# A change to a kernel

A Trainium2 kernel in Tile for eight cores. Each change is traced through the code before it is run; then its result is given, and at the end why.

## The inputs

From the reference program:

~~~python
D_MODEL = 1024
BATCH = 1
SEQ = 256
DEPTH = 4
GRID_W = 64
CTX_LEN = 256
N_MIXERS = 3
N_MLA_LAYERS = (DEPTH + 2) // 3
N_NA_LAYERS = (DEPTH + 1) // 3
N_SWA_LAYERS = DEPTH // 3
D_FF = -(-8 * D_MODEL // (3 * 256)) * 256
NORM_EPS = 1e-6
ROPE_THETA = 10000.0
NEG_INF = -1e30
Q_BLOCK = 128
MLA_HEADS = D_MODEL // 128
MLA_Q_LORA = D_MODEL // 4
MLA_KV_LORA = D_MODEL // 4
MLA_NOPE = 128
MLA_ROPE = 64
MLA_V = 128
NA_HEADS = D_MODEL // 64
NA_HEAD_DIM = 64
NA_WIN_ROWS = 8
NA_WIN_COLS = 16
SWA_HEADS = D_MODEL // 64
SWA_KV_HEADS = SWA_HEADS // 8
SWA_HEAD_DIM = 64
SWA_WINDOW = 128
SWA_BLOCK = 128
kernel_name = "hybrid_mla_na_swa_dit_trunk"
_drawn_inputs = setup_float32
def setup_float32(seed: int = 0) -> dict:
    key = jax.random.key(0)
    keys = iter(jax.random.split(key, 32))
    D = D_MODEL
    def normal(shape, std=1.0):
        return jax.random.normal(next(keys), shape, jnp.float32) * std
    def weight(shape, fan_in, gain=1.0):
        return normal(shape, gain * fan_in ** -0.5)
    def norm_gain(shape):
        return 1.0 + normal(shape, 0.05)
    return {
        "x": normal((BATCH, SEQ, D)),
        "c": normal((BATCH, D)),
        "ctx": normal((BATCH, CTX_LEN, D)),
        "c_ctx": normal((D,)),
        "w_mod": weight((DEPTH, D, 6 * D), D, 0.5),
        "b_mod": normal((DEPTH, 6 * D), 0.02),
        "g_pre_mix": norm_gain((DEPTH, D)),
        "g_post_mix": norm_gain((DEPTH, D)),
        "g_pre_ffn": norm_gain((DEPTH, D)),
        "g_post_ffn": norm_gain((DEPTH, D)),
        "w_ffn_in": weight((DEPTH, D, 2 * D_FF), D),
        "w_ffn_out": weight((DEPTH, D_FF, D), D_FF),
        "mla_w_in": weight((N_MLA_LAYERS, D, MLA_Q_LORA + MLA_KV_LORA + MLA_ROPE), D),
        "mla_g_q": norm_gain((N_MLA_LAYERS, MLA_Q_LORA)),
        "mla_w_uq": weight((N_MLA_LAYERS, MLA_Q_LORA, MLA_HEADS * (MLA_NOPE + MLA_ROPE)), MLA_Q_LORA),
        "mla_g_kv": norm_gain((N_MLA_LAYERS, MLA_KV_LORA)),
        "mla_w_ukv": weight((N_MLA_LAYERS, MLA_KV_LORA, MLA_HEADS * (MLA_NOPE + MLA_V)), MLA_KV_LORA),
        "mla_w_o": weight((N_MLA_LAYERS, MLA_HEADS * MLA_V, D), MLA_HEADS * MLA_V),
        "na_w_qkv": weight((N_NA_LAYERS, D, 3 * NA_HEADS * NA_HEAD_DIM), D),
        "na_rpb": normal((N_NA_LAYERS, NA_HEADS, 2 * NA_WIN_ROWS - 1, 2 * NA_WIN_COLS - 1), 0.1),
        "na_w_o": weight((N_NA_LAYERS, NA_HEADS * NA_HEAD_DIM, D), NA_HEADS * NA_HEAD_DIM),
        "swa_w_qkv": weight((N_SWA_LAYERS, D, (SWA_HEADS + 2 * SWA_KV_HEADS) * SWA_HEAD_DIM), D),
        "swa_sink": normal((N_SWA_LAYERS, SWA_HEADS), 0.5),
        "swa_w_o": weight((N_SWA_LAYERS, SWA_HEADS * SWA_HEAD_DIM, D), SWA_HEADS * SWA_HEAD_DIM),
    }
def setup_float32(seed=0):
    import zlib
    import numpy as np
    out = dict(_drawn_inputs(seed))
    spreads = {}
    factors = {'mla_g_q': 6.902, 'na_rpb': 8.0, 'swa_sink': 24.796}
    for name, (base, spread) in spreads.items():
        noise = np.random.default_rng([zlib.crc32(name.encode()), seed]).standard_normal(out[name].shape)
        drawn = base * np.exp(spread * noise) if base else spread * noise
        out[name] = jnp.asarray(drawn.astype(out[name].dtype))
    for name, factor in factors.items():
        out[name] = (out[name] * factor).astype(out[name].dtype)
    return out
def setup_inputs():
    return {k: jnp.asarray(v).astype(jnp.bfloat16) for k, v in setup_float32(0).items()}
~~~

## The kernel

This version passes the check below.

~~~python
import numpy as np
import ml_dtypes
import concourse.bass as bass
import concourse.tile as tile
from concourse import mybir
BF = mybir.dt.bfloat16
F32 = mybir.dt.float32
AF = mybir.ActivationFunctionType
OP = mybir.AluOpType
AX = mybir.AxisListType
GROUP = [list(range(8))]
ALL = ("core_a", "core_b", "hbm")
EPS = 1e-6
NEG = -1e30
T = 32
FF = 352
def input_shard_spec():
    return {
        "x": (None, ALL, None),
        "ctx": (None, ALL, None),
        "w_ffn_out": (None, ALL, None),
        "mla_w_uq": (None, None, ALL),
        "mla_w_ukv": (None, None, ALL),
        "na_rpb": (None, ALL, None, None),
        "swa_sink": (None, ALL),
    }
def _tables():
    t = np.arange(256)
    inv = 10000.0 ** (-np.arange(16, dtype=np.float64) / 16)
    ang = np.concatenate([(t // 64)[:, None] * inv, (t % 64)[:, None] * inv], axis=-1)
    cos, sin = np.cos(ang).T, np.sin(ang).T
    c2 = np.concatenate([cos, cos], 0)
    s2 = np.concatenate([-sin, sin], 0)
    p = np.arange(128)
    ident = np.eye(128)
    ones = np.ones((128, 128))
    pdup = ((p[:, None] % 64) == (p[None, :] % 64)).astype(np.float64)
    flip = ((p[:, None] // 64 == p[None, :] // 64) & (p[:, None] % 64 == 63 - p[None, :] % 64)).astype(np.float64)
    q = p[:, None]
    k = p[None, :]
    m0 = np.where(k <= q, 0.0, NEG)
    m1 = np.where(k >= q, 0.0, NEG)
    qc = 63 - (p % 64)
    cs = np.clip(qc - 8, 0, 48)
    kc = np.arange(64)
    nam = np.where((kc[None, :] >= cs[:, None]) & (kc[None, :] < cs[:, None] + 16), 0.0, NEG)
    first = np.concatenate([ident, ones, pdup], 1)
    rest = np.concatenate(
        [flip, np.concatenate([c2, s2], 0), np.concatenate([c2, c2], 0), np.concatenate([s2, s2], 0), m0, m1, nam], 1
    )
    ctxcs = np.zeros((128, 256))
    ctxcs[0:64] = 1.0
    cspe = np.concatenate([np.concatenate([c2, s2], 0), ctxcs], 1)
    bf = lambda a: np.ascontiguousarray(a.astype(ml_dtypes.bfloat16))
    return bf(first), bf(rest), bf(cspe)
def kernel(tc, ins, outs):
    nc = tc.nc
    first_np, rest_np, cspe_np = _tables()
    first_d = nc.inline_tensor(first_np, name="tab_first")
    rest_d = nc.inline_tensor(rest_np, name="tab_rest")
    cspe_d = nc.inline_tensor(cspe_np, name="tab_cspe")
    pid = nc.sync.partition_id()
    kv = pid // 4
    nc.scalar.preload_act_table_set("natural_log_exp_and_others")
    from contextlib import ExitStack
    with ExitStack() as es:
        cst = es.enter_context(tc.sbuf_pool(name="cst", bufs=1))
        wmp = es.enter_context(tc.sbuf_pool(name="wmp", bufs=3))
        wfp = es.enter_context(tc.sbuf_pool(name="wfp", bufs=2))
        wop = es.enter_context(tc.sbuf_pool(name="wop", bufs=2))
        wap = es.enter_context(tc.sbuf_pool(name="wap", bufs=1))
        act = es.enter_context(tc.sbuf_pool(name="act", bufs=2))
        big = es.enter_context(tc.psum_pool(name="big", bufs=6))
        stp = es.enter_context(tc.psum_pool(name="stp", bufs=1))
        paced = []
        def dma(out, in_, depth=2):
            d = nc.sync.dma_start(out=out, in_=in_)
            if len(paced) >= depth:
                tc.add_manual_dep(
                    d.ins,
                    paced[-depth].ins.name,
                    mybir.DependencyInfo(mybir.DependencyClass.Sync, mybir.DependencyReason.DATA),
                    reason="pace",
                )
            paced.append(d)
        qdma = nc.scalar.dma_start
        def c_tile(shape, dt, name):
            return cst.tile(shape, dt, name=name, tag=name)
        def a_tile(shape, dt, tag, bufs=None):
            if bufs is None:
                return act.tile(shape, dt, name=tag, tag=tag)
            return act.tile(shape, dt, name=tag, tag=tag, bufs=bufs)
        def bank(dt=F32):
            return big.tile([128, 512] if dt == F32 else [128, 1024], dt, name="bank", tag="bank")
        sm0 = c_tile([16, 128], BF, "sm0")
        sm1 = c_tile([34, 128], BF, "sm1")
        sm2 = c_tile([126, 128], BF, "sm2")
        rows = lambda nm: ins[nm][:, :].rearrange("l (k p) -> (l k) p", p=128)
        qdma(out=sm0[0:8, :], in_=rows("c"))
        qdma(out=sm0[8:16, :], in_=ins["c_ctx"][:].rearrange("(k p) -> k p", p=128))
        tf = c_tile([128, 384], BF, "tf")
        qdma(out=tf[:], in_=first_d[:, :])
        dma(out=sm1[0:2, :], in_=ins["b_mod"][0, 0:2048].rearrange("(m n) -> m n", m=2)[:, bass.ds(pid * 128, 128)], depth=8)
        xin = {"c": c_tile([32, 1024], BF, "xin_c"), "x": c_tile([32, 1024], BF, "xin_x")}
        qdma(out=xin["c"][:], in_=ins["ctx"][0, :, :])
        qdma(out=sm1[2:34, :], in_=rows("g_pre_mix"))
        qdma(out=xin["x"][:], in_=ins["x"][0, :, :])
        ident, ones, pdup = tf[:, 0:128], tf[:, 128:256], tf[:, 256:384]
        wm0 = wmp.tile([128, 8, 2, 128], BF, name="wmod", tag="wmod")
        src0 = ins["w_mod"][0, :, :].rearrange("(k p) n -> p k n", p=128)
        for m in range(2):
            dma(out=wm0[:, :, m, :], in_=src0[:, :, bass.ds(pid * 128 + m * 1024, 128)], depth=8)
        def load_bias():
            for a, nm in enumerate(["mla_g_q", "mla_g_kv"]):
                dma(out=sm2[22 + a * 4 : 26 + a * 4, :], in_=rows(nm), depth=8)
            for a, nm in enumerate(["g_post_mix", "g_pre_ffn", "g_post_ffn"]):
                dma(out=sm2[30 + a * 32 : 62 + a * 32, :], in_=rows(nm), depth=8)
            dma(out=sm2[0:4, :], in_=ins["b_mod"][0, 2048:6144].rearrange("(r m p) -> r m p", m=4, p=128)[bass.ds(pid, 1), :, :].rearrange("r m p -> (r m) p"), depth=8)
            for l in range(1, 4):
                dma(out=sm2[l * 6 - 2 : l * 6 + 4, :], in_=ins["b_mod"][l, :].rearrange("(r m p) -> r m p", m=6, p=128)[bass.ds(pid, 1), :, :].rearrange("r m p -> (r m) p"), depth=8)
        wmod = {}
        def load_wmod(i):
            src = ins["w_mod"][i, :, :].rearrange("(k p) n -> p k n", p=128)
            wmod[i] = []
            base, wid = (2048, 256) if i == 0 else (0, 384)
            for h in range(2):
                w = wmp.tile([128, 8, wid], BF, name="wmod", tag="wmod")
                for kk in range(2):
                    dma(
                        out=w[:, kk * 4 : kk * 4 + 4, :],
                        in_=src[:, kk * 4 : kk * 4 + 4, bass.ds(pid * (2 * wid) + base + h * wid, wid)],
                        depth=4 if i == 0 else 2,
                    )
                wmod[i].append(w)
        tr = c_tile([128, 1216], BF, "tr")
        cs_own = c_tile([128, 2, T], BF, "cs_own")
        mla = []
        def load_wo(src, dp=2):
            w = wop.tile([128, 8, 1024], BF, name="wo", tag="wo")
            src = src.rearrange("(k p) n -> p k n", p=128)
            for kk in range(4):
                dma(out=w[:, kk * 2 : kk * 2 + 2, :], in_=src[:, kk * 2 : kk * 2 + 2, :], depth=dp)
            return w
        def load_mla(j):
            d = {}
            dp = 4 if j == 0 else 2
            d["win"] = wap.tile([128, 8, 576], BF, name="mwin", tag="mwin")
            wsrc = ins["mla_w_in"][j, :, :].rearrange("(k p) n -> p k n", p=128)
            for kk in range(4):
                dma(out=d["win"][:, kk * 2 : kk * 2 + 2, :], in_=wsrc[:, kk * 2 : kk * 2 + 2, :], depth=3 if j == 0 else dp)
            if j == 0:
                load_bias()
                dma(out=cs_own[:], in_=cspe_d[:, :].rearrange("p (s n) -> p s n", s=2)[:, :, bass.ds(pid * T, T)], depth=8)
            d["uq"] = wap.tile([128, 2, 256], BF, name="muq", tag="muq")
            dma(out=d["uq"][:, :, 0:192], in_=ins["mla_w_uq"][j, :, :].rearrange("(k p) n -> p k n", p=128), depth=dp)
            d["ukv"] = wap.tile([128, 2, 256], BF, name="mukv", tag="mukv")
            dma(out=d["ukv"][:], in_=ins["mla_w_ukv"][j, :, :].rearrange("(k p) n -> p k n", p=128), depth=dp)
            if j == 0:
                dma(out=tr[:], in_=rest_d[:, :], depth=dp)
                d["wo"] = load_wo(ins["mla_w_o"][j, :, :], dp)
            d["wpe"] = wap.tile([128, 8, 128], BF, name="mwpe", tag="mwpe")
            mla.append(d)
        def derive_mla(j):
            d = mla[j]
            cp = nc.vector.tensor_copy if j else nc.scalar.copy
            cp(d["wpe"][:, :, 0:64], d["win"][:, :, 512:576])
            cp(d["wpe"][:, :, 64:96], d["win"][:, :, 544:576])
            cp(d["wpe"][:, :, 96:128], d["win"][:, :, 512:544])
        def derive_uq(j):
            d = mla[j]
            nc.vector.tensor_copy(d["uq"][:, :, 192:224], d["uq"][:, :, 160:192])
            nc.vector.tensor_copy(d["uq"][:, :, 224:256], d["uq"][:, :, 128:160])
        ffn = []
        def load_ffn(i):
            dp = 3 if i == 0 else 2
            w = wfp.tile([128, 8, 2, FF], BF, name="fin", tag="fin")
            src = ins["w_ffn_in"][i, :, :].rearrange("(k p) (g n) -> p k g n", p=128, g=2)
            for g in range(2):
                for kk in range(2):
                    dma(out=w[:, kk * 4 : kk * 4 + 4, g, :], in_=src[:, kk * 4 : kk * 4 + 4, g, bass.ds(pid * FF, FF)], depth=dp)
            wo = wfp.tile([128, 3, 1024], BF, name="fout", tag="fout")
            for kk in range(2):
                dma(out=wo[:, kk, :], in_=ins["w_ffn_out"][i, kk * 128 : kk * 128 + 128, :], depth=dp)
            dma(out=wo[0:96, 2, :], in_=ins["w_ffn_out"][i, 256:352, :], depth=dp)
            ffn.append((w, wo))
        load_mla(0)
        load_wmod(0)
        flip = tr[:, 0:128]
        csx = tr[:, 128:384]
        c2t = tr[:, 384:640]
        s2t = tr[:, 640:896]
        m0, m1 = tr[:, 896:1024], tr[:, 1024:1152]
        nam = tr[:, 1152:1216]
        csc = c_tile([128, 1], F32, "csc")
        nc.vector.memset(csc[0:64, :], 1.0)
        nc.vector.memset(csc[64:128, :], 0.0)
        epsb = c_tile([128, 1], F32, "epsb")
        nc.vector.memset(epsb[:], EPS)
        load_ffn(0)
        load_wmod(1)
        naw = c_tile([128, 8, 3, 128], BF, "naw")
        nsrc = ins["na_w_qkv"][0, :, :].rearrange("(k p) (j n) -> p k j n", p=128, j=3)
        for j in range(3):
            for kk in range(2):
                dma(out=naw[:, kk * 4 : kk * 4 + 4, j, :], in_=nsrc[:, kk * 4 : kk * 4 + 4, j, bass.ds(pid * 128, 128)])
        nawo = load_wo(ins["na_w_o"][0, :, :])
        braw = c_tile([128, 2, 2, 256], BF, "braw")
        rpb = ins["na_rpb"]
        for h in range(2):
            for qr in range(4):
                src = bass.AP(rpb[:].tensor, h * 465 + (7 - qr) * 31 - 48, [[1, 64], [31, 4], [1, 64]])
                a = qr % 2
                dma(out=braw[a * 64 : a * 64 + 64, h, qr // 2, :].rearrange("p (r c) -> p r c", r=4), in_=src)
        load_ffn(1)
        load_wmod(2)
        sww = c_tile([128, 8, 4, 128], BF, "sww")
        swv = c_tile([128, 8, 64], BF, "swv")
        ssrc = ins["swa_w_qkv"][0, :, :].rearrange("(k p) n -> p k n", p=128)
        dma(out=sww[:, :, 0, :], in_=ssrc[:, :, bass.ds(pid * 128, 128)])
        dma(out=sww[:, :, 2, 0:64], in_=ssrc[:, :, bass.ds(kv * 64 + 1024, 64)])
        dma(out=swv[:], in_=ssrc[:, :, bass.ds(kv * 64 + 1152, 64)])
        swo = load_wo(ins["swa_w_o"][0, :, :])
        sinkr = c_tile([128, 2], BF, "sinkr")
        dma(out=sinkr[:], in_=ins["swa_sink"][:, :].partition_broadcast(128) if False else bass.AP(ins["swa_sink"][:].tensor, 0, [[0, 128], [1, 2]]))
        load_ffn(2)
        load_wmod(3)
        load_mla(1)
        mla[1]["wo"] = load_wo(ins["mla_w_o"][1, :, :])
        load_ffn(3)
        bias = c_tile([128, 2, 2, 256], BF, "bias")
        sinkp = c_tile([128, 2], F32, "sinkp")
        nsink = c_tile([128, 2], F32, "nsink")
        def derive_na():
            for h in range(2):
                for qt in range(2):
                    v = lambda t: t[:, h, qt, :].rearrange("p (r c) -> p r c", r=4)
                    nc.vector.scalar_tensor_tensor(
                        out=v(bias), in0=v(braw), scalar=8.0, in1=nam.unsqueeze(1).broadcast_to([128, 4, 64]), op0=OP.mult, op1=OP.add
                    )
        def derive_swa():
            qv = sww[:, :, 0, :].rearrange("p k (h s d) -> p k h s d", h=2, s=2)
            qs = sww[:, :, 1, :].rearrange("p k (h s d) -> p k h s d", h=2, s=2)
            for s in range(2):
                for h in range(2):
                    nc.vector.tensor_copy(qs[:, :, h, s, :], qv[:, :, h, 1 - s, :])
            nc.vector.tensor_copy(sww[:, :, 2, 64:128], sww[:, :, 2, 0:64])
            for h in range(2):
                for s in range(2):
                    nc.vector.tensor_copy(
                        sww[:, :, 3, h * 64 + s * 32 : h * 64 + s * 32 + 32], sww[:, :, 2, (1 - s) * 32 : (1 - s) * 32 + 32]
                    )
            nc.vector.tensor_copy(sinkp[:], sinkr[:])
            nc.vector.tensor_scalar(out=nsink[:], in0=sinkr[:], scalar1=-1.0, scalar2=None, op0=OP.mult)
        ps = bank(BF)
        nc.tensor.transpose(ps[:, 0:16], sm0[:, :], ident[0:16, 0:16])
        smT0 = c_tile([128, 16], F32, "smT0")
        nc.vector.tensor_copy(smT0[:], ps[:, 0:16])
        esc = c_tile([128, 16], F32, "esc")
        nc.scalar.activation(esc[:], smT0[:], AF.Exp, scale=-1.0)
        nc.vector.tensor_scalar(out=esc[:], in0=esc[:], scalar1=1e18, scalar2=1.0, op0=OP.min, op1=OP.add)
        nc.vector.reciprocal(esc[:], esc[:])
        sc = c_tile([128, 8, 2], BF, "sc")
        nc.vector.tensor_tensor(
            out=sc[:].rearrange("p k s -> p s k"),
            in0=esc[:].rearrange("p (s k) -> p s k", s=2),
            in1=smT0[:].rearrange("p (s k) -> p s k", s=2),
            op=OP.mult,
        )
        res = {}
        for n in "cx":
            res[n] = c_tile([128, 8, T], F32, f"res_{n}")
        def tokens_in(n):
            psx = bank(BF)
            for k in range(8):
                nc.tensor.transpose(psx[:, k * 32 : k * 32 + 32], xin[n][:, k * 128 : k * 128 + 128], ident[0:32, 0:32])
            nc.vector.tensor_copy(res[n][:].rearrange("p k t -> p (k t)"), psx[:, 0:256])
        smT1 = c_tile([128, 34], F32, "smT1")
        ps = bank(BF)
        nc.tensor.transpose(ps[:, 0:34], sm1[:, :], ident[0:34, 0:34])
        nc.vector.tensor_copy(smT1[:], ps[:, 0:34])
        smT2 = c_tile([128, 126], F32, "smT2")
        def small2():
            ps = bank(BF)
            nc.tensor.transpose(ps[:, 0:126], sm2[:, :], ident[0:126, 0:126])
            nc.vector.tensor_copy(smT2[:], ps[:, 0:126])
        def gain(a, i):
            c0 = 2 if a == 0 else 30 + (a - 1) * 32
            return (smT1 if a == 0 else smT2)[:, c0 + i * 8 : c0 + i * 8 + 8]
        vec = [None] * 4
        stb = stp.tile([128, 512], F32, name="st", tag="st")
        stx = {"x": stb[:, 0:256], "c": stb[:, 256:512]}
        idle = stp.tile([128, 512], F32, name="idle", tag="idle")
        def warm(us):
            for _ in range(int(us / 0.107)):
                nc.tensor.matmul(idle[:, 0:256], ident, tf[:, 0:256], start=True, stop=True)
        def mod_part(i, part, ws, bsrc, cols, nm):
            ps = bank()[:, 0 : nm * 2]
            for m in range(nm):
                for k in range(8):
                    nc.tensor.matmul(ps[:, m * 2 : m * 2 + 2], ws(k, m), sc[:, k, :], start=k == 0, stop=k == 7)
            mt = a_tile([128, 6, 2], F32, "modtx")
            nc.vector.tensor_tensor(
                out=mt[:, 0:nm, :],
                in0=ps.rearrange("p (m s) -> p m s", s=2),
                in1=bsrc[:, cols : cols + nm].unsqueeze(2).broadcast_to([128, nm, 2]),
                op=OP.add,
            )
            M = c_tile([128, 8, nm * 2], F32, f"mods{i}{part}")
            with tc.collective(replica_groups=GROUP, shared_outs=[M[:]], sems=1, stream="m") as cc:
                (recv,) = cc.sems
                inc = cc.remote_dma_broadcast_einops(
                    M[:], mt[:, 0:nm, :].rearrange("p m s -> p (m s)"), remote_sem=recv, repeat="R p f -> S p R f"
                )
                cc.wait_inc(recv, inc, acquire=[M[:]])
            return M
        bc = lambda ap: ap.unsqueeze(2).broadcast_to([128, 8, T])
        def mod_vecs(i, mv, which):
            g = lambda a: gain(a, i).unsqueeze(2).broadcast_to([128, 8, 2])
            V = c_tile([128, len(which), 8, 2], F32, f"vec{i}{which}")
            d = vec[i] if vec[i] is not None else {"x": {}, "c": {}}
            for q, w in enumerate(which):
                m, ga, nm = {"A": (1, 0, "Am"), "G": (2, 1, "Gm"), "F": (4, 2, "Af"), "H": (5, 3, "Gf")}[w]
                if w in "AF":
                    nc.vector.scalar_tensor_tensor(out=V[:, q], in0=mv(m), scalar=1.0, in1=g(ga), op0=OP.add, op1=OP.mult)
                else:
                    nc.vector.tensor_tensor(out=V[:, q], in0=mv(m), in1=g(ga), op=OP.mult)
                for s, n in enumerate("xc"):
                    d[n][nm] = bc(V[:, q, :, s])
            for w, m, nm in (("A", 0, "Bm"), ("F", 3, "Bf")):
                if w in which:
                    B = c_tile([128, 8, 2], BF, f"sh{i}{w}")
                    nc.vector.tensor_copy(B[:], mv(m))
                    for s, n in enumerate("xc"):
                        d[n][nm] = bc(B[:, :, s])
            vec[i] = d
        def mods0a():
            M = mod_part(0, "a", lambda k, m: wm0[:, k, m, :], smT1, 0, 2)
            mod_vecs(0, lambda m: M[:].rearrange("p r (m s) -> p m r s", s=2)[:, m], "A")
        def mods0b():
            M = mod_part(0, "b", lambda k, m: wmod[0][m // 2][:, k, m % 2 * 128 : m % 2 * 128 + 128], smT2, 0, 4)
            v = M[:].rearrange("p r (m s) -> p (r m) s", s=2).rearrange("p (j k) s -> p j k s", j=4)
            mod_vecs(0, lambda m: v[:, m - 2], "GFH")
        def mods(i):
            M = mod_part(i, "", lambda k, m: wmod[i][m // 3][:, k, m % 3 * 128 : m % 3 * 128 + 128], smT2, i * 6 - 2, 6)
            v = M[:].rearrange("p r (m s) -> p (r m) s", s=2).rearrange("p (j k) s -> p j k s", j=6)
            mod_vecs(i, lambda m: v[:, m], "AGFH")
        def rstd_of(n, sq, tag):
            q = stq[n] = 1 - stq.get(n, 0)
            st = stx[n][:, q * 32 : 32 + q * 32]
            for b in range(8):
                nc.tensor.matmul(st, ones, sq[:, b, :], start=b == 0, stop=b == 7)
            lr = a_tile([128, T], F32, f"l{tag}")
            r = a_tile([128, T], BF, tag)
            nc.scalar.activation(lr[:], st, AF.Ln, scale=1.0 / 1024.0, bias=epsb[:, 0:1])
            nc.scalar.activation(r[:], lr[:], AF.Exp, scale=-0.5)
            return r
        stq = {}
        def prenorm(n, A, B, first=False):
            sq = a_tile([128, 8, T], BF, f"sq_{n}")
            nc.scalar.activation(sq[:], res[n][:], AF.Square)
            y = a_tile([128, 8, T], BF, f"y_{n}", 1)
            rb = lambda r: r[:].unsqueeze(1).broadcast_to([128, 8, T])
            if first:
                r = rstd_of(n, sq, f"r_{n}")
                nc.vector.tensor_tensor(out=y[:], in0=res[n][:], in1=rb(r), op=OP.mult)
                yield 0.3, 3.0
                yield "need", "mods0a"
                nc.vector.tensor_tensor(out=y[:], in0=y[:], in1=A(), op=OP.mult)
            else:
                nc.vector.tensor_tensor(out=y[:], in0=res[n][:], in1=A(), op=OP.mult)
                r = rstd_of(n, sq, f"r_{n}")
                nc.vector.tensor_tensor(out=y[:], in0=y[:], in1=rb(r), op=OP.mult)
            h = a_tile([128, 8, T], BF, f"h_{n}", 1)
            mark[1] = nc.vector.tensor_tensor(out=h[:], in0=y[:], in1=B(), op=OP.add)
            return h
        def gather(n, src, f):
            ev = a_tile([128, 8, f], BF, f"ev_{n}", 1)
            with tc.collective(replica_groups=GROUP, shared_outs=[ev[:]], sems=1, stream=n) as cc:
                (recv,) = cc.sems
                inc = cc.remote_dma_broadcast_einops(ev[:], src, remote_sem=recv, repeat="R p f -> S p R f")
                cc.wait_inc(recv, inc, acquire=[ev[:]])
            return ev
        def exchange(n, tx):
            rx = a_tile([128, 8, 256], BF, f"rx_{n}", 1)
            with tc.collective(replica_groups=GROUP, shared_outs=[rx[:]], sems=1, stream=n) as cc:
                (recv,) = cc.sems
                inc = cc.remote_dma_broadcast_einops(rx[:], tx[:], remote_sem=recv, rearrange="R p S f -> S p R f")
                cc.wait_inc(recv, inc, acquire=[rx[:]])
            return rx
        def heads_out(n, oT, wo):
            rx = a_tile([128, 8, T], BF, f"ra_{n}", 1)
            with tc.collective(replica_groups=GROUP, shared_outs=[rx[:]], sems=1, stream=n) as cc:
                (recv,) = cc.sems
                inc = cc.remote_dma_broadcast_einops(
                    rx[:], oT[:].rearrange("p (s t) -> p s t", s=8), remote_sem=recv, rearrange="R p S f -> S p R f"
                )
                cc.wait_inc(recv, inc, acquire=[rx[:]])
            def mm(o, u):
                for f in range(4):
                    fb = u * 4 + f
                    for r in range(8):
                        nc.tensor.matmul(
                            o[:, f * T : f * T + T], wo[:, r, fb * 128 : fb * 128 + 128], rx[:, r, :], start=r == 0, stop=r == 7
                        )
            yield 0.1, 2.0
            return mm
        def outproj(n, kt):
            tx = a_tile([128, 8, 256], BF, f"tx_{n}", 1)
            txv = tx[:].rearrange("p s (f t) -> p f s t", f=8)
            L = len(kt)
            groups = [(0, 1), (2, 3), (4, 5), (6,), (7,)]
            banks = [None] * 5
            def mm(g, ks, f):
                if banks[g] is None:
                    banks[g] = bank()
                fb = groups[g][f]
                for i in ks:
                    w, a = kt[i]
                    nc.tensor.matmul(
                        banks[g][:, f * 256 : f * 256 + 256], w[:, fb * 128 : fb * 128 + 128], a, start=i == 0, stop=i == L - 1
                    )
            if L > 1:
                for g in range(2):
                    mm(g, range(L - 1), 0)
            for g, fbs in enumerate(groups):
                for f in range(len(fbs)):
                    mm(g, range(L - 1, L) if L > 1 and g < 2 and f == 0 else range(L), f)
                w = len(fbs)
                src = banks[g][:, 0 : w * 256].rearrange("p (f s t) -> p f s t", f=w, s=8)
                dst = txv[:, fbs[0] : fbs[0] + w]
                if g % 2 == 0:
                    nc.scalar.copy(dst, src)
                else:
                    nc.vector.tensor_copy(dst, src)
                if g == 1:
                    yield 0.107 * 4 * L, 0.0
            rx = exchange(n, tx)
            yield 0.1 * 4 * L, 2.9
            def mm(o, u):
                for r in range(8):
                    nc.tensor.matmul(o[:, 0:128], ident, rx[:, r, u * 128 : u * 128 + 128], start=r == 0, stop=r == 7)
            return mm
        def residual(n, mm, G):
            sq = a_tile([128, 8, T], BF, f"sq_{n}")
            t1 = a_tile([128, 8, T], BF, f"t1_{n}", 1)
            o = [bank(), bank()]
            for u in range(2):
                mm(o[u], u)
            for u in range(2):
                fs = slice(u * 4, u * 4 + 4)
                ov = o[u][:, 0:128].rearrange("p (f t) -> p f t", f=4)
                if u == 0:
                    nc.scalar.activation(sq[:, fs], ov, AF.Square)
                nc.vector.tensor_tensor(out=t1[:, fs], in0=ov, in1=G[:, fs], op=OP.mult)
                if u == 1:
                    nc.scalar.activation(sq[:, fs], ov, AF.Square)
            yield 0.85, 0.7
            r = rstd_of(n, sq, f"r_{n}")
            nc.vector.tensor_tensor(out=t1[:], in0=t1[:], in1=r[:].unsqueeze(1).broadcast_to([128, 8, T]), op=OP.mult)
            mark[0] = nc.vector.tensor_tensor(out=res[n][:], in0=res[n][:], in1=t1[:], op=OP.add)
            yield 0.25, 1.8
        def ffn_block(n, i, ev):
            w, wo = ffn[i]
            hv = ev[:].rearrange("p r (f t) -> p f r t", f=8)
            kt = []
            gs = [None] * 3
            pu = None
            for g, m in ((0, 0), (0, 1), (0, 2), (1, 0), (1, 1), (1, 2)):
                sz = 128 if m < 2 else 96
                ps = bank()[0:sz, 0:256]
                for k in range(8):
                    nc.tensor.matmul(ps, w[:, k, g, m * 128 : m * 128 + sz], hv[:, k], start=k == 0, stop=k == 7)
                if g == 0:
                    e = a_tile([128, 256], F32, f"e_{n}")
                    nc.scalar.activation(e[0:sz, :], ps, AF.Exp, scale=-1.0)
                    nc.vector.tensor_scalar(out=e[0:sz, :], in0=e[0:sz, :], scalar1=1e18, scalar2=1.0, op0=OP.min, op1=OP.add)
                    nc.scalar.activation(e[0:sz, :], e[0:sz, :], AF.Ln)
                    nc.scalar.activation(e[0:sz, :], e[0:sz, :], AF.Exp, scale=-1.0)
                    gt = a_tile([128, 256], BF, f"gs{m}_{n}", 1)
                    nc.vector.tensor_tensor(out=gt[0:sz, :], in0=ps, in1=e[0:sz, :], op=OP.mult)
                    gs[m] = gt
                else:
                    h = a_tile([128, 256], BF, f"hf{m}_{n}", 1)
                    nc.vector.tensor_tensor(out=h[0:sz, :], in0=ps, in1=gs[m][0:sz, :], op=OP.mult)
                    kt.append((wo[0:sz, m, :], h[0:sz, :]))
                yield 0.86, 0.0
            return (yield from outproj(n, kt))
        def softmax(n, S, nk, scale, sink=None):
            u = smi[0] = (smi[0] + 1) % 4
            nm = a_tile([128, 1], F32, f"nm{u}_{n}")
            nc.vector.reduce_max(nm[:], S[:, 0 : nk * 128], axis=AX.X)
            if sink is None:
                nc.vector.tensor_scalar(out=nm[:], in0=nm[:], scalar1=-scale, scalar2=None, op0=OP.mult)
            else:
                nc.vector.tensor_scalar(out=nm[:], in0=nm[:], scalar1=-scale, scalar2=nsink[:, sink : sink + 1], op0=OP.mult, op1=OP.min)
            P = a_tile([128, nk * 128], BF, f"P_{n}", 4)
            sm = a_tile([128, 1], F32, f"sm{u}_{n}")
            nc.scalar.activation(P[:, 0 : nk * 128], S[:, 0 : nk * 128], AF.Exp, scale=scale, bias=nm[:], accum_out=sm[:])
            if sink is not None:
                ek = a_tile([128, 1], F32, f"ek{u}_{n}")
                nc.scalar.activation(ek[:], nm[:], AF.Exp, bias=sinkp[:, sink : sink + 1])
                nc.vector.tensor_tensor(out=sm[:], in0=sm[:], in1=ek[:], op=OP.add)
            nc.vector.reciprocal(sm[:], sm[:])
            nc.vector.tensor_scalar(out=P[:, 0 : nk * 128], in0=P[:, 0 : nk * 128], scalar1=sm[:], scalar2=None, op0=OP.mult)
            return P
        smi = [0]
        def transP(P, nk, PT, qt, e):
            pt = bank(BF)
            for k in range(nk):
                nc.tensor.transpose(pt[:, k * 128 : k * 128 + 128], P[:, k * 128 : k * 128 + 128], ident)
            o, i_ = PT[:, 0:nk, qt * 128 : qt * 128 + 128], pt[:, 0 : nk * 128].rearrange("p (k q) -> p k q", k=nk)
            if e:
                nc.scalar.copy(o, i_)
            else:
                nc.vector.tensor_copy(o, i_)
        mk = {}
        def mla_lat(n, j, h):
            d = mla[j]
            si = "xc".index(n)
            pv = bank()[:, 0 : 5 * T].rearrange("p (m t) -> p m t", m=5)
            for m in range(5):
                for k in range(8):
                    w = d["win"][:, k, m * 128 : m * 128 + 128] if m < 4 else d["wpe"][:, k, :]
                    nc.tensor.matmul(pv[:, m, :], w, h[:, k, :], start=k == 0, stop=k == 7)
            if n == "c" and j == 0:
                small2()
            sq = a_tile([128, 4, T], BF, f"sl_{n}")
            nc.scalar.activation(sq[:], pv[:, 0:4, :], AF.Square)
            pe = a_tile([128, T], BF, f"pe_{n}")
            nc.vector.tensor_tensor(out=pe[:], in0=pv[:, 4, :], in1=cs_own[:, si, :], op=OP.mult)
            t2 = a_tile([128, 4, T], BF, f"t2_{n}")
            for a in range(2):
                gq = smT2[:, 22 + a * 4 + j * 2 : 24 + a * 4 + j * 2].unsqueeze(2).broadcast_to([128, 2, T])
                nc.vector.tensor_tensor(out=t2[:, a * 2 : a * 2 + 2, :], in0=pv[:, a * 2 : a * 2 + 2, :], in1=gq, op=OP.mult)
            yield 1.1, 0.4
            st = stx[n][:, 64:128].rearrange("p (a t) -> p a t", a=2)
            for a in range(2):
                for b in range(2):
                    nc.tensor.matmul(st[:, a, :], ones, sq[:, a * 2 + b, :], start=b == 0, stop=b == 1)
            r = a_tile([128, 2, T], F32, f"rl_{n}")
            nc.scalar.activation(r[:], st, AF.Ln, scale=1.0 / 256.0, bias=epsb[:, 0:1])
            nc.scalar.activation(r[:], r[:], AF.Exp, scale=-0.5)
            tl = a_tile([128, 5, T], BF, f"tl_{n}")
            pd = stx[n][:, 128:160]
            nc.tensor.matmul(pd, pdup, pe[:], start=True, stop=True)
            nc.vector.tensor_copy(tl[:, 4, :], pd)
            for a in range(2):
                tm = nc.vector.tensor_tensor(
                    out=tl[:, a * 2 : a * 2 + 2, :],
                    in0=t2[:, a * 2 : a * 2 + 2, :],
                    in1=r[:, a, :].unsqueeze(1).broadcast_to([128, 2, T]),
                    op=OP.mult,
                )
            ev = gather(n, tl[:].rearrange("p m t -> p (m t)"), 5 * T)
            if n == "c" and j == 0:
                with tc.issue_after(tm.ins):
                    derive_uq(0)
            yield 0.2, 3.0
            return ev
        def mla_kv(n, j, ev):
            d = mla[j]
            L = ev[:].rearrange("p r (m t) -> p m r t", m=5)
            kn = a_tile([128, 256], BF, f"kn_{n}", 1)
            kp = a_tile([128, 256], BF, f"kp_{n}", 1)
            vv = a_tile([128, 2, 128], BF, f"vv_{n}", 1)
            kvl = a_tile([128, 2, 256], BF, f"kvl_{n}", 1)
            nc.vector.tensor_copy(kvl[:].rearrange("p k (r t) -> p k r t", r=8), L[:, 2:4])
            nc.gpsimd.tensor_copy(kp[:].rearrange("p (r t) -> p r t", r=8), L[:, 4])
            ps = bank()
            for k in range(2):
                nc.tensor.matmul(ps[:, 0:256], d["ukv"][:, k, 0:128], L[:, 2 + k], start=k == 0, stop=k == 1)
            for tt in range(2):
                for k in range(2):
                    nc.tensor.matmul(
                        ps[:, 256 + tt * 128 : 384 + tt * 128],
                        kvl[:, k, tt * 128 : tt * 128 + 128],
                        d["ukv"][:, k, 128:256],
                        start=k == 0,
                        stop=k == 1,
                    )
            nc.scalar.copy(kn[:], ps[:, 0:256])
            nc.scalar.copy(vv[:].rearrange("p t v -> p (t v)"), ps[:, 256:512])
            mk[n] = (kn, kp, vv)
            yield 0.4, 0.0
        def mla_attn(n, j, ev):
            d = mla[j]
            L = ev[:].rearrange("p r (m t) -> p m r t", m=5)
            ps = bank()
            for k in range(2):
                nc.tensor.matmul(ps[:, 0:256], d["uq"][:, k, 0:128], L[:, k], start=k == 0, stop=k == 1)
            ps2 = bank()
            for k in range(2):
                nc.tensor.matmul(ps2[:, 0:256], d["uq"][:, k, 128:256], L[:, k], start=k == 0, stop=k == 1)
            qn = a_tile([128, 256], BF, f"qn_{n}", 1)
            qp = a_tile([128, 256], BF, f"qp_{n}", 1)
            nc.scalar.copy(qn[:], ps[:, 0:256])
            if n == "x":
                nc.vector.tensor_tensor(out=qp[:], in0=ps2[:, 0:256], in1=csx, op=OP.mult)
            else:
                nc.vector.tensor_scalar(out=qp[:], in0=ps2[:, 0:256], scalar1=csc[:, 0:1], scalar2=None, op0=OP.mult)
            yield 0.4, 0.0
            if not (n == "c" and False):
                yield from mla_kv(n, j, ev)
                events[("kv", n, j * 3)] = 0
            yield 0.0, 0.5
            srcs = ["c", "x"] if n == "x" else ["c"]
            if n == "x":
                yield "need", ("kv", "c", j * 3)
            nk = 2 * len(srcs)
            PT = a_tile([128, nk, 256], BF, f"PT0_{n}", 1)
            Ps = []
            for qt in range(2):
                S = bank()
                for i, s in enumerate(srcs):
                    kn, kp, _ = mk[s]
                    nc.tensor.matmul(S[:, i * 256 : i * 256 + 256], qn[:, qt * 128 : qt * 128 + 128], kn[:], start=True, stop=False)
                    nc.tensor.matmul(S[:, i * 256 : i * 256 + 256], qp[:, qt * 128 : qt * 128 + 128], kp[:], start=False, stop=True)
                Ps.append(softmax(n, S, nk, 192.0 ** -0.5))
            yield 0.2 * nk, 1.4
            for qt in range(2):
                transP(Ps[qt], nk, PT, qt, qt % 2)
                yield 0.06 * nk, 0.3
            po = bank()
            for k in range(nk):
                vv = mk[srcs[k // 2]][2]
                nc.tensor.matmul(po[:, 0:256], vv[:, k % 2, :], PT[:, k, :], start=k == 0, stop=k == nk - 1)
            oT = a_tile([128, 256], BF, f"oT_{n}", 1)
            nc.scalar.copy(oT[:], po[:, 0:256])
            yield 0.1 * nk, 0.0
            return (yield from heads_out(n, oT, d["wo"]))
        def heads2(n, qT, kvs, vd, wo, extra=None, sinks=False):
            nk = 2 * len(kvs)
            oT = a_tile([128, 256], BF, f"oT_{n}", 1)
            Ps = {}
            for h in range(2):
                hp = slice(h * 64, h * 64 + 64)
                for qt in range(2):
                    S = bank()
                    for i, (kT, _) in enumerate(kvs):
                        segs = extra(i, h, qt) if extra is not None else [(0, 256, None)]
                        for lo, hi, ad in segs:
                            reg = S[:, i * 256 + lo : i * 256 + hi]
                            nc.tensor.matmul(reg, qT[hp, qt * 128 : qt * 128 + 128], kT[hp, lo:hi], start=True, stop=ad is None)
                            if ad is not None:
                                nc.tensor.matmul(reg, ad[0], ad[1], start=False, stop=True)
                    Ps[h, qt] = softmax(n, S, nk, 0.125, sink=h if sinks else None)
                yield 0.12 * nk, 0.0 if h == 0 else 0.8
            po = bank()
            for h in range(2):
                hp = slice(h * 64, h * 64 + 64)
                PT = a_tile([128, nk, 256], BF, f"PT{h}_{n}", 1)
                for qt in range(2):
                    transP(Ps[h, qt], nk, PT, qt, qt % 2)
                    yield 0.06 * nk, 0.4
                for k in range(nk):
                    V = kvs[k // 2][1]
                    lhs = V[:, k % 2, h * 64 : h * 64 + 64] if vd == 128 else V[:, k % 2, :]
                    nc.tensor.matmul(po[hp, 0:256], lhs, PT[:, k, :], start=k == 0, stop=k == nk - 1)
            nc.scalar.copy(oT[:], po[:, 0:256])
            yield 0.1 * nk, 0.0
            return (yield from heads_out(n, oT, wo))
        nak = {}
        def proj(hv, w):
            ps = bank()
            for k in range(8):
                nc.tensor.matmul(ps[:, 0:256], w(k), hv[:, k], start=k == 0, stop=k == 7)
            return ps
        def flat(n, ev):
            hc = a_tile([128, 8, 256], BF, "hc", 1)
            src = ev[:].rearrange("p r (f t) -> p f r t", f=8)
            for q in range(2):
                nc.vector.tensor_copy(hc[:, q * 4 : q * 4 + 4, :].rearrange("p f (r t) -> p f r t", r=8), src[:, q * 4 : q * 4 + 4])
            return hc
        def vproj(n, hc, w, vd):
            ps = bank()
            V = a_tile([128, 2, vd], BF, f"V_{n}", 1)
            for tt in range(2):
                for k in range(8):
                    nc.tensor.matmul(
                        ps[:, tt * vd : tt * vd + vd], hc[:, k, tt * 128 : tt * 128 + 128], w(k), start=k == 0, stop=k == 7
                    )
            nc.scalar.copy(V[:].rearrange("p t v -> p (t v)"), ps[:, 0 : 2 * vd])
            return V
        def na_block(n, ev):
            hv = ev[:].rearrange("p r (f t) -> p f r t", f=8)
            hc = flat(n, ev)
            qk = [None, None]
            for j in (1, 0):
                ps = proj(hv, lambda k: naw[:, k, j, :])
                t = a_tile([128, 256], BF, f"qk{j}_{n}", 1)
                if j:
                    nc.vector.tensor_copy(t[:], ps[:, 0:256])
                else:
                    nc.scalar.copy(t[:], ps[:, 0:256])
                qk[j] = t
                yield 0.86, 0.0
            V = vproj(n, hc, lambda k: naw[:, k, 2, :], 128)
            nak[n] = (qk[1], V)
            events[("kv", n, 1)] = 0
            yield 1.0, 0.0
            if n == "x":
                yield "need", ("kv", "c", 1)
                kvs = [nak["c"], nak["x"]]
                extra = lambda i, h, qt: [(0, 256, (flip, bias[:, h, qt, :]) if i == 1 else None)]
            else:
                kvs, extra = [nak["c"]], None
            return (yield from heads2(n, qk[0], kvs, 128, nawo, extra))
        swk = {}
        def swa_block(n, ev):
            hv = ev[:].rearrange("p r (f t) -> p f r t", f=8)
            hc = flat(n, ev)
            qk = [None, None]
            for j in (1, 0):
                t = a_tile([128, 256], BF, f"qk{j}_{n}", 1)
                ps = proj(hv, lambda k: sww[:, k, j * 2, :])
                if n == "c":
                    if j:
                        nc.vector.tensor_copy(t[:], ps[:, 0:256])
                    else:
                        nc.scalar.copy(t[:], ps[:, 0:256])
                else:
                    for k in range(8):
                        nc.tensor.matmul(ps[:, 256:512], sww[:, k, j * 2 + 1, :], hv[:, k], start=k == 0, stop=k == 7)
                    ta = a_tile([128, 256], F32, "ropa", 1)
                    tb = a_tile([128, 256], F32, "ropb", 1)
                    nc.vector.tensor_tensor(out=ta[:], in0=ps[:, 0:256], in1=c2t, op=OP.mult)
                    nc.vector.tensor_tensor(out=tb[:], in0=ps[:, 256:512], in1=s2t, op=OP.mult)
                    nc.vector.tensor_tensor(out=t[:], in0=ta[:], in1=tb[:], op=OP.add)
                qk[j] = t
                yield 0.86 if n == "c" else 1.7, 0.0
            V = vproj(n, hc, lambda k: swv[:, k, :], 64)
            swk[n] = (qk[1], V)
            events[("kv", n, 2)] = 0
            yield 0.6, 0.0
            if n == "x":
                yield "need", ("kv", "c", 2)
                kvs = [swk["c"], swk["x"]]
                def extra(i, h, qt):
                    if i == 0:
                        return [(0, 256, None)]
                    if qt == 0:
                        return [(0, 128, None), (128, 256, (ident, m0))]
                    return [(0, 128, (ident, m1)), (128, 256, None)]
            else:
                kvs, extra = [swk["c"]], None
            return (yield from heads2(n, qk[0], kvs, 64, swo, extra, sinks=True))
        events = {}
        def mix_in(n, i):
            yield "need", ("mods", i)
            h = yield from prenorm(n, lambda: vec[i][n]["Am"], lambda: vec[i][n]["Bm"], first=i == 0)
            if i in (0, 3):
                yield 0.25, 1.5
                return (yield from mla_lat(n, i // 3, h))
            ev = gather(n, h[:].rearrange("p f t -> p (f t)"), 256)
            if n == "c" and i == 2:
                with tc.issue_after(mark[1].ins):
                    derive_swa()
            yield 0.25, 3.9
            return ev
        def mix(n, i, ev):
            if i in (0, 3):
                return mla_attn(n, i // 3, ev)
            return na_block(n, ev) if i == 1 else swa_block(n, ev)
        def layer(n, i, ev):
            rx = yield from mix(n, i, ev)
            yield "need", ("gates", i)
            yield from residual(n, rx, vec[i][n]["Gm"])
            h = yield from prenorm(n, lambda: vec[i][n]["Af"], lambda: vec[i][n]["Bf"])
            ev = gather(n, h[:].rearrange("p f t -> p (f t)"), 256)
            yield 0.25, 3.9
            if n == "c":
                events[("ffn", i)] = 0
            rx = yield from ffn_block(n, i, ev)
            yield from residual(n, rx, vec[i][n]["Gf"])
            with tc.issue_after(mark[0].ins):
                if n == "x" and i == 0:
                    derive_na()
                elif n == "c" and i == 1:
                    derive_mla(1)
                    derive_uq(1)
        def stream(n):
            if n == "x":
                yield 0.0, 3.0
            tokens_in(n)
            yield 0.2, 0.5
            for i in range(4):
                ev = yield from mix_in(n, i)
                if n == "c" and i == 3:
                    yield from mla_kv(n, 1, ev)
                    events[("kv", n, 3)] = 0
                    return
                yield from layer(n, i, ev)
        mark = [None, None]
        def side():
            yield 0.0, 0.1
            mods0a()
            events["mods0a"] = events[("mods", 0)] = 0
            derive_mla(0)
            yield 0.5, 13.0
            mods0b()
            events[("gates", 0)] = 0
            yield 0.8, 1.0
            for i in range(1, 4):
                yield "need", ("ffn", i - 1)
                yield 0.0, 3.0
                mods(i)
                events[("mods", i)] = events[("gates", i)] = 0
                yield 1.3, 0.0
        def merge(gens, order):
            clock = 0.0
            ready = {n: 0.0 for n in gens}
            block = {n: None for n in gens}
            while gens:
                for n in gens:
                    if block[n] is not None and block[n] in events:
                        ready[n] = max(ready[n], events[block[n]])
                        block[n] = None
                live = [n for n in order if n in gens and block[n] is None]
                now = [n for n in live if ready[n] <= clock]
                n = now[0] if now else min(live, key=lambda q: ready[q])
                if ready[n] - clock > 0.4 and clock > 5.0:
                    warm((ready[n] - clock) * 0.7)
                clock = max(clock, ready[n])
                try:
                    a, b = next(gens[n])
                except StopIteration:
                    del gens[n]
                    continue
                if a == "need":
                    block[n] = b
                    continue
                clock += a * 1.22
                ready[n] = clock + b
                for k in events:
                    if events[k] == 0:
                        events[k] = clock
        with tc.manual_schedule(engines={mybir.EngineType.PE}):
            merge({"m": side(), "c": stream("c"), "x": stream("x")}, "mcx")
        rb = a_tile([128, 8, T], BF, "rb")
        nc.vector.tensor_copy(rb[:], res["x"][:])
        pz = bank(BF)
        for fb in range(8):
            q, b = fb // 2, fb % 2
            nc.tensor.transpose(pz[q * 32 : q * 32 + 32, b * 128 : b * 128 + 128], rb[:, fb, :], ident, tile_position=(0, q * 32))
        ot = a_tile([128, 256], BF, "ot")
        nc.vector.tensor_copy(ot[:], pz[:, 0:256])
        ev = gather("x", ot[:], 256)
        for q in range(4):
            dst = outs[0][0, :, :].rearrange("(r t) n -> t r n", t=T)
            (nc.sync if q % 2 else nc.scalar).dma_start(out=dst[:, :, q * 256 : q * 256 + 256], in_=ev[q * 32 : q * 32 + 32, :, :])
~~~

## The check

Each version is built for the chip and then run in the instruction-level simulator with its race detector on. The run must end, and the outputs must be finite and agree with the reference within bounds. A version can fail by a data race, a semaphore race, a deadlock, NaN or inf, wrong values, a read of memory that it has not written, or a refusal by the build. The simulator fills memory that was never written with NaN and refuses most reads of bytes that still belong to an earlier tile. Tile gives a tile its slot at its first write; tiles of one tag take their slots in the order in which the code first writes them, while other ready work may be reordered; a deadlock over slots is found when the kernel is built.

## Change 1, to the kernel above

~~~diff
--- before.py
+++ after.py
@@ -517,6 +517,8 @@
         def mla_lat(n, j, h):
             d = mla[j]
             si = "xc".index(n)
+            if j:
+                yield "need", "mla1"
             pv = bank()[:, 0 : 5 * T].rearrange("p (m t) -> p m t", m=5)
             for m in range(5):
                 for k in range(8):
@@ -707,6 +709,7 @@
             return (yield from heads2(n, qk[0], kvs, 128, nawo, extra))
         swk = {}
         def swa_block(n, ev):
+            yield "need", "swa"
             hv = ev[:].rearrange("p r (f t) -> p f r t", f=8)
             hc = flat(n, ev)
             qk = [None, None]
@@ -755,6 +758,7 @@
             if n == "c" and i == 2:
                 with tc.issue_after(mark[1].ins):
                     derive_swa()
+                events["swa"] = 0
             yield 0.25, 3.9
             return ev
         def mix(n, i, ev):
@@ -778,9 +782,10 @@
                 elif n == "c" and i == 1:
                     derive_mla(1)
                     derive_uq(1)
+                    events["mla1"] = 0
         def stream(n):
             if n == "x":
-                yield 0.0, 3.0
+                yield 0.0, 2.0
             tokens_in(n)
             yield 0.2, 0.5
             for i in range(4):
@@ -835,7 +840,7 @@
                     if events[k] == 0:
                         events[k] = clock
         with tc.manual_schedule(engines={mybir.EngineType.PE}):
-            merge({"m": side(), "c": stream("c"), "x": stream("x")}, "mcx")
+            merge({"m": side(), "c": stream("c"), "x": stream("x")}, "mxc")
         rb = a_tile([128, 8, T], BF, "rb")
         nc.vector.tensor_copy(rb[:], res["x"][:])
         pz = bank(BF)
~~~

### Trace

1. Hunks in order.
 - `mla_lat` gains `yield "need", "mla1"` for j=1, ahead of `bank()`.
 - `swa_block` gains `yield "need", "swa"`, ahead of `flat`.
 - `mix_in` sets `events["swa"]` after `derive_swa()`.
 - `layer` sets `events["mla1"]` after `derive_mla(1)` and `derive_uq(1)`.
 - Stream x's initial delay goes from 3.0 to 2.0.
 - `merge` order becomes "mxc". This changes trace order, PE order and first-write order of the shared tags (`bank`, `hc`, `modtx`). No shape or semaphore is edited.

2. Some writes sit in c's code only: `small2()` in `mla_lat` (c, j=0) fills `smT2`, and `derive_uq(0)` fills `uq[:, :, 192:256]`. Does x now read either first? Running `merge`:
 - m to 0.1; x to 2.0; c tokens, clock 0.244, c ready 0.744.
 - m runs `mods0a` and `derive_mla(0)`: clock 0.854, m ready 13.854.
 - c prenorm: clock 1.22, ready 4.22.
 - x tokens at 2.0, ready 2.744; x prenorm: clock 3.11, ready 6.11.
 - c finishes its norm at 4.22: clock 4.525, ready 4.525+1.5 = 6.025.
 
 c at 6.025 beats x at 6.11, so c's `mla_lat` with `small2()` comes first, by 0.085. x still has its own norm step, then enters `mla_lat` at 9.172. The margin is safe because these are fixed constants.

3. `derive_uq(0)` is traced at 7.767. x's `mla_attn` starts at about 14.83, after c's `mla_kv` (event near 12.13). x's read of `uq[:, k, 128:256]` therefore follows its writer, and `need ("kv","c",0)` holds at 16.4.

4. `hc` has one slot shared by c and x. `flat` writes it, two yields pass, then `vproj` reads it. If x entered after c's `flat` and before c's `vproj`, x's `vproj` on PE would wait for a slot that c's later PE work frees. Does x, now preferred, enter that window? Continuing:
 - c residual at 19.741, x residual at 23.388; c's ffn gather ready 28.63, x's ready 31.435.
 - c runs three ffn steps to 31.778, then x takes over. m runs `mods(1)`, ending 34.413.
 - x ends its ffn and outproj at 42.689, ready 45.589. c ends its outproj at about 50.21, ready 53.109.
 - x: `derive_na`, then mix_in(1) at 50.545, ready 54.750. c residual at 53.109, clock 54.146, ready 54.846.
 - x at 54.750 runs `flat`, two projections and `vproj` with 0.0 delays, to 58.068, then blocks on `("kv","c",1)`.
 - c gathers at about 60.2 and runs `flat` at 64.378 through `vproj`, to 67.696, while x stays blocked.
 
 The intervals do not cross in layer 1; the order is x, then c.

5. Layer 2, same question. x heads_out at 72.965, c after it. x's ffn and outproj run from 83.471 to 92.796. c's ffn starts there and sets `("ffn",1)` at 93.845; `mods(2)` ends 98.566. x gathers at 100.97, ready 105.174, and blocks on "swa". c ends layer 1 at 112.096, passes mix_in(2), and "swa" is set at 112.401. c is not ready until 116.301. x runs `flat` to `vproj` until 117.281, c only afterwards. No crossing here either.

6. Does x read `sww`, `sinkp` or `nsink` before `derive_swa`? The need precedes every use, and the event is set after the derive lines. For `wpe` and `uq` of j=1, "mla1" is set after both derives. c itself finds "mla1" present. A value of 0 left in `events` still passes the test `block[n] in events`.

7. Could `merge` empty `live`? x blocked leaves c live; m waits for c's ffn events; c waits for `("mods",i)`, which m sets. In layer 3 c ends after setting `("kv","c",3)`, which releases x. No cycle.

8. Weight slots: `wmod` has three. Layer 3's second tile waits for `mods(2)`, at 98.566, ahead of `derive_mla(1)` at 112.096, which needs the `mwin` load queued behind it. `mwpe` and `muq` of j=0 have had all readers traced by then. `fin`/`fout` of layer 2 wait for both layer-0 ffns, done by about 50.2. No DMA waits on PE work that waits on that DMA.

9. PSUM: x and c can trace eight S banks over six slots, but each is released by `softmax` on DVE and ACT, not by later PE work. `po` holds one bank per stream. In `stb` each group's matmuls are contiguous, so one `start` cannot cut another open sum, the danger the Trainium skill's PSUM page describes.

10. `mark[0]` may be x's when c derives; that instruction is already traced, so the edge points backward. The riskiest access is x's `smT2` read, closed by c's 6.025 against x's 6.11; next is `hc`, closed by the "kv" and "swa" needs and the clock. No fault has been found, so a pass is the forecast.

Verdict before the run: it passes the check (chance of passing: 84 in 100).

### Result

The version passed the check.

## Why change 1 passed

A near version read memory that it had not written, or went out of bounds:

~~~text
concourse.bass_interp.WorkerFailure: Worker process crashed during simulation: 1 (exit code 1), 2 (exit code 1), 3 (exit code 1), 5 (exit code 1), 6 (exit code 1), 7 (exit code 1), 8 (exit code 1)
Worker 1 raised RuntimeError: Attempt to read data for sbuf tensor sww_227 (id: 35) accessed memory that's partially uninitialized
(The other workers' errors are in this exception's `raised`, and on stderr.)
~~~

From that version to this one:

~~~diff
--- before.py
+++ after.py
@@ -518,4 +518,6 @@
             d = mla[j]
             si = "xc".index(n)
+            if j:
+                yield "need", "mla1"
             pv = bank()[:, 0 : 5 * T].rearrange("p (m t) -> p m t", m=5)
             for m in range(5):
@@ -708,4 +710,5 @@
         swk = {}
         def swa_block(n, ev):
+            yield "need", "swa"
             hv = ev[:].rearrange("p r (f t) -> p f r t", f=8)
             hc = flat(n, ev)
@@ -756,4 +759,5 @@
                 with tc.issue_after(mark[1].ins):
                     derive_swa()
+                events["swa"] = 0
             yield 0.25, 3.9
             return ev
@@ -779,7 +783,8 @@
                     derive_mla(1)
                     derive_uq(1)
+                    events["mla1"] = 0
         def stream(n):
             if n == "x":
-                yield 0.0, 3.0
+                yield 0.0, 2.0
             tokens_in(n)
             yield 0.2, 0.5
~~~

The likeliest place to break was x reading `sww` before c's code had traced `derive_swa`. That function alone fills `sww[:, :, 1, :]`, `sww[:, :, 3, :]` and `sww[:, :, 2, 64:128]`. With "mxc", x runs ahead: recounted, x is ready for layer 2 near 105.18, while c calls `derive_swa` near 112.1. Dependencies follow the order in which the code is traced, so a read traced before its write gets no edge to it.

`yield "need", "swa"` stands before every `sww` use in `swa_block`, and `events["swa"] = 0` follows `derive_swa()`. x is therefore held until c has traced the writes, and Tile then orders the reads behind them.

The near version already has "mxc" but lacks both lines, and starts x at 3.0. Its message names `sww` as "partially uninitialized". Likely the read is x's first projection, j=1, of `sww[:, k, 2, :]`, whose upper half is a derived copy; the message does not name the instruction. The rule comes from the code's trace order and this message.

The near version is the original kernel with "mxc" in place of "mcx" and nothing else changed. So x's start at 3.0 did not protect these reads; in the original, "mcx", which prefers c, kept the order with no event behind it. "mla1" is meant to guard the c-derived `wpe` and `uq` in the same manner, but c sets it before "swa", so here it never holds x; a version without only that guard was not run.

On a chip. No chip run of this version is shown, and a pass in the simulator leaves that open.

The trace in hindsight. Step 6 decided it: "The need precedes every use, and the event is set after the derive lines." Step 5 shows x really did arrive first and had to wait.

Step 10 is false where it says the `smT2` read is "closed by c's 6.025 against x's 6.11". 6.11 is only when x becomes ready for its norm step, which it resumes at 7.367; it enters `mla_lat` at 9.172, as step 2 itself has, so the margin is 3.147, not the 0.085 that step 2 gives.

Step 1 is false where it lists `modtx` among the shared tags whose first-write order changes: only `mod_part` writes it, and `side()` alone calls that, in a fixed order.

The recounted clocks otherwise agree to within about 0.003. The pass settles, for the simulator, the doubts over `hc` slots, weight slots and the merge's progress.

To carry over. When a change alters which stream is traced first, list the tiles that only one stream's code derives, and check that the other stream's first read is gated by an event set after those writes rather than by estimated times.
